# A change to a kernel

A Trainium2 kernel in Tile for eight cores. Each change is traced through the code before it is run; then its result is given, and at the end why.

## The inputs

From the reference program:

~~~python
D_MODEL = 2048
BATCH = 1
SEQ = 256
DEPTH = 2
N_MIXERS = 2
N_LAYERS_A = (DEPTH + 1) // 2
N_LAYERS_B = DEPTH // 2
CHUNK = 128
SGU_WIDTH = D_MODEL
SGU_GROUP = 128
SGU_HEADS = SGU_WIDTH // SGU_GROUP
SSM_WIDTH = D_MODEL
SSM_GROUP = 16
SSM_HEADS = SSM_WIDTH // SSM_GROUP
SSM_STATE = 64
DT_MIN = 1e-3
DT_MAX = 1e-1
FFN_HIDDEN = 5632
CONV_WIDTH = 3
EPS = 1e-6
kernel_name = 'hybrid_sgu_s5_convffn'
_first_inputs = setup_float32
~~~

The reference program's inputs, by name, type and shape, before any split over the cores:

~~~text
x: bfloat16 [1, 256, 2048]
norm_mix_g: bfloat16 [2, 2048]
norm_ffn_g: bfloat16 [2, 2048]
a_w_in: bfloat16 [1, 2048, 4096]
a_g_v: bfloat16 [1, 2048]
a_w_s: bfloat16 [1, 16, 128, 128]
a_b_s: bfloat16 [1, 16, 128]
a_w_out: bfloat16 [1, 2048, 2048]
b_w_in: bfloat16 [1, 2048, 2048]
b_a_re: bfloat16 [1, 128, 64]
b_a_im: bfloat16 [1, 128, 64]
b_log_dt: bfloat16 [1, 128]
b_b_re: bfloat16 [1, 128, 64, 16]
b_b_im: bfloat16 [1, 128, 64, 16]
b_c_re: bfloat16 [1, 128, 16, 64]
b_c_im: bfloat16 [1, 128, 16, 64]
b_d: bfloat16 [1, 2048]
b_w_glu: bfloat16 [1, 2048, 4096]
f_w_up: bfloat16 [2, 2048, 11264]
f_conv_w: bfloat16 [2, 3, 11264]
f_conv_b: bfloat16 [2, 11264]
f_w_down: bfloat16 [2, 5632, 2048]
final_g: bfloat16 [2048]
~~~

## The kernel

This version passes the check below. Parts that the changes do not touch are left out, as marked.

~~~python
import math
from concourse import mybir
import concourse.bass as bass
from concourse.masks import make_identity
BF = mybir.dt.bfloat16
F16 = mybir.dt.float16
F32 = mybir.dt.float32
I32 = mybir.dt.int32
ALU = mybir.AluOpType
ACTF = mybir.ActivationFunctionType
AX = mybir.AxisListType
ET = mybir.EngineType
# ... lines 13 to 15 left out
HID = 704
# ... lines 17 to 20 left out
def input_shard_spec():
    return {
        "a_g_v": (None, ALLAX),
        "a_w_s": (None, ALLAX, None, None),
        "a_b_s": (None, ALLAX, None),
# ... lines 26 to 37 left out
def kernel(tc, ins, outs):
    nc = tc.nc
    out = outs[0]
    V, S, P, T = nc.vector, nc.scalar, nc.gpsimd, nc.tensor
    with (
        tc.sbuf_pool(name="const", bufs=1) as cp,
        tc.sbuf_pool(name="work", bufs=2) as kp,
        tc.psum_pool(name="pmm", bufs=4) as pm,
        tc.psum_pool(name="pdn", bufs=4) as pd,
    ):
        def psm(shape, dt=F32, name="pm"):
            return pm.tile(shape, dt, name=name, tag="pm")
        def psd(shape, dt=F32, name="pd"):
            return pd.tile(shape, dt, name=name, tag="pd")
        def const(shape, dt, name):
            return cp.tile(shape, dt, name=name)
        def work(shape, dt, name, tag=None, bufs=2):
            return kp.tile(shape, dt, name=name, tag=tag or name, bufs=bufs)
        pid = nc.sync.partition_id()
        bufN = [const([128, 8, 2, 130], F16, f"bufN{h}") for h in range(4)]
        bufH = [[const([128, 8, 2, 128], BF, f"bufH{h}{s}") for s in range(3)] for h in range(2)]
        NST = 12
        gst = [const([128, 8, 1], F32, f"gst{i}") for i in range(NST)]
        shared = [*bufN, *bufH[0], *bufH[1], *gst]
# ... lines 62 to 66 left out
        idb = const([128, 128], BF, "idb")
        make_identity(nc, idb[:])
        idf = const([128, 128], F32, "idf")
        V.tensor_copy(idf[:], idb[:])
        idh = const([128, 128], F16, "idh")
        V.tensor_copy(idh[:], idb[:])
        onf = const([128, 128], F32, "onf")
        V.memset(onf[:], 1.0)
        gmd = const([128, 1], F32, "gmd")
        mhalf = const([128, 1], F32, "mhalf")
        V.memset(mhalf[:], -0.5)
        hm = [[const([128, 2, 128], BF, f"hm{h}{s}") for s in range(3)] for h in range(2)]
        for h in range(2):
            P.memset(hm[h][2][64:128, 1, :], 0.0)
        nmsg = [const([128, 2, 130], F16, f"nmsg{h}") for h in range(2)]
        P.memset(nmsg[0][:, :, 0:2], 0.0)
# ... lines 83 to 89 left out
        def carver(flat):
            at = [0]
            def carve(shape, dt):
# ... lines 93 to 100 left out
                names = "abcde"[:len(shape)]
                return a.rearrange(f"p ({' '.join(names)}) -> p {' '.join(names)}", **dict(zip(names, shape)))
            return carve
        in_upv = carver(upv[:].rearrange("p k c -> p (k c)"))
        in_dn = carver(dn[:].rearrange("p r i c -> p (r i c)"))
        pend = []
        def wload(dst, src, depth=4):
            i = nc.sync.dma_start(dst, src)
            if len(pend) >= depth:
                tc.add_manual_dep(i.ins, pend[-depth].ins.name, mybir.DependencyInfo(mybir.DependencyClass.Sync, mybir.DependencyReason.DATA), reason="paced weights")
            pend.append(i)
        kpc = lambda a: a.rearrange("(k p) c -> p k c", p=128)
        def load_up(l, depth, part=slice(0, 4)):
            wu = ins["f_w_up"]
            for dst, c0, n in ((up0[:, :, 0:256], 0, 256), (up0[:, :, 256:512], FH, 256), (upg, 256, 448), (upv, FH + 256, 448))[part]:
                for k0 in range(0, 16, 4):
                    wload(dst[:, k0:k0 + 4, :], kpc(wu[l, 128 * k0:128 * k0 + 512, bass.ds(pid * HID + c0, n)]), depth)
        def load_dn(l, depth):
            wd = ins["f_w_down"][l].rearrange("(r q) c -> q r c", r=8)
            for i in range(6):
                n = 128 if i < 5 else 64
                wload(dn[0:n, :, i, :], wd[128 * i:128 * i + n], depth)
        xin = ins["x"]
        xr = [in_upv([2048], BF) for h in range(2)]
        for h in range(2):
            nc.sync.dma_start(xr[h], xin[0, 128 * h:128 * h + 128, :])
        w_in = ins["a_w_in"]
        for c0, s0 in ((256, 2048), (0, 0)):
            for k0 in range(0, 16, 8):
                wload(wA[:, k0:k0 + 8, c0:c0 + 256], kpc(w_in[0, 128 * k0:128 * k0 + 1024, bass.ds(pid * 256 + s0, 256)]), 8)
        wload(wA[:, :, 512:768], kpc(ins["a_w_out"][0]), 8)
        gr4 = const([64, 128], BF, "gr4")
        for i, nm in enumerate(("norm_mix_g", "norm_ffn_g")):
            S.dma_start(gr4[32 * i:32 * i + 32, :], ins[nm][:].rearrange("l (k p) -> (l k) p", p=128))
        wsr = const([128, 2, 128], BF, "wsr")
# ... lines 136 to 143 stand in the diff
        P.dma_start(a3[:, 1, :], ins["b_a_im"][0].rearrange("(q e) p -> q (e p)", e=2))
        P.dma_start(ldt[:], ins["b_log_dt"][0].rearrange("(q e) -> q e", e=2))
        P.dma_start(gr[6:8, :], ins["b_d"][0, :].rearrange("(k p) -> k p", p=128))
        xsh = in_upv([2, 256], BF)
        braw = in_dn([2, 8, 16], BF)
        craw = in_dn([2, 2, 64], BF)
# ... lines 150 to 164 stand in the diff
            tc.manual_schedule(engines={ET.PE, ET.DVE, ET.Activation, ET.Pool}),
        ):
            nsem = [0]
            def allgather(dst, src, pat):
                sem = cc.sems[nsem[0]]
                nsem[0] += 1
                inc = cc.remote_dma_broadcast_einops(dst, src, remote_sem=sem, repeat=pat)
                cc.wait_inc(sem, inc, acquire=[dst])
            nst = [0]
            def gather_stat(st):
                g = gst[nst[0] % NST]
                nst[0] += 1
                allgather(g[:], st, "R p f -> S p R f")
                return g[:].rearrange("p r f -> p (r f)")
            def rsq(src, name, add_eps=True):
                if add_eps:
                    e = work([128, 1], F32, "rsqe")
                    V.tensor_scalar(e[:], src, 2048 * EPS, None, op0=ALU.add)
                    src = e[:]
                r = work([128, 1], F32, name)
                P.tensor_tensor(r[:], src, mhalf[:], op=ALU.pow)
                return r
            def bcast_cols(r, scale, pool=psd):
                dg = work([128, 128], F32, "dg", tag="m5", bufs=6)
                V.tensor_scalar(dg[:], idf[:], r, scale, op0=ALU.mult, op1=ALU.mult)
                ps = pool([128, 128], name="rb")
                T.matmul(ps[:], onf[:], dg[:], start=True, stop=True)
                return ps
            ga64 = const([64, 1], F32, "ga64")
            V.tensor_reduce(ga64[:], gr4[:], op=ALU.max, axis=AX.X, apply_absolute_value=True)
            ps = psm([1, 64])
            T.transpose(ps[:], ga64[:], idf[0:64, 0:64])
            ps16 = psm([128, 16], BF)
            T.transpose(ps16[:], gr4[0:16, :], idb[0:16, 0:16])
            g16 = const([128, 16], F32, "g16")
            V.tensor_copy(g16[:], ps16[:])
            gm1 = const([1, 4], F32, "gm1")
            V.tensor_reduce(gm1[:], ps[:].rearrange("p (g k) -> p g k", k=16), op=ALU.max, axis=AX.X)
            V.tensor_scalar(gm1[:], gm1[:], TINY, None, op0=ALU.max)
            ps = psm([128, 4])
            T.matmul(ps[:], onf[0:1, :], gm1[:], start=True, stop=True)
# ... lines 206 to 212 stand in the diff
                ss = work([128, 2], F32, "xss")
                j1 = plain(bufH[0][1])
                S.activation(j1[:, 0:1024], xr[h][:, 0:1024], ACTF.Square, accum_out=ss[:, 0:1])
                j2 = plain(bufH[0][2])
                V.scalar_tensor_tensor(j2[:, 0:1024], xr[h][:, 1024:2048], 1.0, xr[h][:, 1024:2048], op0=ALU.mult, op1=ALU.mult, accum_out=ss[:, 1:2])
                s1 = work([128, 1], F32, "xs1")
                V.scalar_tensor_tensor(s1[:], ss[:, 0:1], 2048 * EPS, ss[:, 1:2], op0=ALU.add, op1=ALU.add)
                r = rsq(s1[:], "xrr", False)
# ... lines 221 to 227 stand in the diff
                    S.activation(xn, xr[h][:, 512 * q:512 * q + 512], ACTF.Copy, scale=xsc[h][:])
                    ps = psd([128, 4, 128], F16)
# ... lines 230 to 241 stand in the diff
                for i in range(3):
                    T.transpose(ps[:, i, :], af[:, i, :], idf[0:8, 0:8])
                pr3 = const([128, 3, 8], F32, "pr3")
                V.tensor_copy(pr3[:], ps[:])
# ... lines 246 to 251 stand in the diff
                P.iota(mi32[:, 9:NM], pattern=[[8, 33]], base=-8, channel_multiplier=0)
                mul = const([128, NM], F32, "mul")
                V.tensor_copy(mul[:], mi32[:])
                MAGIC = 12582912.0
                def frac(dst, src, tmp):
                    V.tensor_scalar(tmp, src, MAGIC, None, op0=ALU.add)
                    V.tensor_scalar(tmp, tmp, -MAGIC, None, op0=ALU.add)
                    V.tensor_tensor(dst, src, tmp, op=ALU.subtract)
                sm = lambda nm: const([128, 8], F32, nm)
# ... lines 261 to 280 stand in the diff
                rotc = ang[:, 1, :, 9:NM]
                rneg = const([128, 8, 33], F32, "rneg")
                V.tensor_scalar(rneg[:], ang[:, 0, :, 9:NM], -1.0, None, op0=ALU.mult)
                rsn = (rneg[:], ang[:, 0, :, 9:NM])
                smul = const([128, 2, 8, 17], F32, "smul")
# ... lines 286 to 291 stand in the diff
                V.tensor_tensor(q1[:], li, li, op=ALU.mult)
                V.tensor_tensor(den[:], den[:], q1[:], op=ALU.add)
                V.reciprocal(den[:], den[:])
                V.tensor_scalar(am1[:], pw[:, 0, :, 1], -1.0, None, op0=ALU.add)
                V.tensor_tensor(q1[:], am1[:], lr, op=ALU.mult)
                V.tensor_tensor(q2[:], ai_, li, op=ALU.mult)
                V.tensor_tensor(q1[:], q1[:], q2[:], op=ALU.add)
                V.tensor_tensor(qr[:], q1[:], den[:], op=ALU.mult)
                V.tensor_tensor(q1[:], ai_, lr, op=ALU.mult)
# ... lines 301 to 307 stand in the diff
                V.tensor_tensor(bt[:, 0], braw[:, 0], b3(qr[:]), op=ALU.mult)
                V.tensor_tensor(bt[:, 1], braw[:, 1], b3(qi[:]), op=ALU.mult)
                V.tensor_tensor(bb[:, 0], bt[:, 0], bt[:, 1], op=ALU.subtract)
# ... lines 311 to 317 stand in the diff
                    V.tensor_reduce(mhp[:, e:e + 1], i4[:, :, e, :], op=ALU.add, axis=AX.XY)
                mpr = const([128, 4], F32, "mpr")
                V.tensor_reduce(mpr[:], idf[:].rearrange("p (q c) -> p q c", c=32), op=ALU.add, axis=AX.X)
                ce = const([128, 2, 2, 128], BF, "ce")
                ps = psm([128, 4, 128], BF)
                for ri in range(2):
                    for t in range(2):
                        cpad = work([128, 2, 64], BF, "cpad")
                        V.tensor_tensor(cpad[:], craw[:, ri, t, :].unsqueeze(1).to_broadcast([128, 2, 64]), mhp[:].unsqueeze(2).to_broadcast([128, 2, 64]), op=ALU.mult)
                        T.transpose(ps[:, 2 * ri + t, :], cpad[:].rearrange("p a b -> p (a b)"), idb[:])
                V.tensor_copy(ce[:].rearrange("p a b c -> p (a b) c"), ps[:])
                cu = in_kk([2, 8, 16], F32)
                ce5 = ce[:].rearrange("p r t (q e c) -> p r (t q) e c", e=2, c=16)
                for e in range(2):
                    for ri in range(2):
                        V.tensor_copy(cu[64 * e:64 * e + 64, ri], ce5[64 * e:64 * e + 64, ri, :, e, :])
                cen = const([128, 2, 128], BF, "cen")
                V.tensor_scalar(cen[:], ce[:, 1], -1.0, None, op0=ALU.mult)
                mhn = const([128, 2], F32, "mhn")
                V.tensor_scalar(mhn[:], mhp[:], -1.0, None, op0=ALU.mult)
                xe = const([128, 2, 8, 8, 32], BF, "xe")
                ye = const([128, 2, 8, 8, 32], BF, "ye")
                tab = xT5[:].rearrange("p r n t c -> p (r n t c)").bitcast(F32).rearrange("p (a n q c) -> p a n q c", a=2, n=8, q=8)
                def power_apply(dst, src, p0, neg):
                    bt4 = lambda a: a.unsqueeze(1).to_broadcast([128, 8, 8, 16])
                    pt4 = lambda ri: pw[:, ri, :, p0:p0 + 8].rearrange("p q n -> p n q").unsqueeze(3).to_broadcast([128, 8, 8, 16])
# ... lines 344 to 357 stand in the diff
                    for n in range(0, 8, 2):
                        ps = psm([128, 4, 128], BF)
# ... lines 360 to 366 stand in the diff
                        t = a % 2
                        xs = lambda ri: xe[:, ri, n + a // 2, 4 * t:4 * t + 4, :].rearrange("p q c -> p (q c)")
                        T.matmul(ps[:, a, :], xs(0), ce[:, 0, t, :], start=True, stop=False)
# ... lines 370 to 395 stand in the diff
            vt, vst, ut, ust = [], [], [], []
            for h in range(2):
                psv = psm([128, 256], name="psv")
                for k in range(16):
                    T.matmul(psv[:], xT[h][:, k, :], wA[:, k, 256:512], start=k == 0, stop=k == 15)
                v = in_dn([256], F32)
                S.activation(v[:], psv[:], ACTF.Gelu_apprx_tanh, scale=gmx[:, 0:1])
                st = work([128, 1], F32, "vst")
                vj = work([128, 256], F32, "vj", tag="t1k", bufs=5)
                S.activation(vj[:], v[:], ACTF.Square, accum_out=st[:])
                vst.append(gather_stat(st[:]))
# ... lines 407 to 412 stand in the diff
                u = in_dn([256], F32)
                S.activation(u[:], psu[:], ACTF.Gelu_apprx_tanh, scale=gmx[:, 0:1])
                ut.append(u)
                um = work([128, 1], F32, "um")
                V.tensor_reduce(um[:], u[:], op=ALU.max, axis=AX.X, apply_absolute_value=True)
                V.tensor_scalar(um[:], um[:], sbd[:], TINY, op0=ALU.mult, op1=ALU.max)
                ust.append(gather_stat(um[:]))
            wsT = const([128, 2, 128], BF, "wsT")
            ps = psm([128, 2, 128], BF)
            for i in range(2):
                T.transpose(ps[:, i, :], wsr[:, i, :], idb[:])
            V.tensor_copy(wsT[:], ps[:])
            P.affine_select(out=wsT[:], in_=wsT[:], pattern=[[0, 2], [1, 128]], compare_op=ALU.is_ge, fill=0.0, base=0, channel_multiplier=-1)
            for h in range(2):
                ps = psm([128, 2, 128], BF)
                for m in range(2):
# ... lines 429 to 434 stand in the diff
                vr = work([128, 256], F16, "vr", tag="m5", bufs=6)
                V.tensor_scalar(vr[:], vt[h][:], rv[:], SQD, op0=ALU.mult, op1=ALU.mult)
                bd = reduce1(nc, work, ust[h], ALU.max, "bd")
                f = work([128, 1], F32, "f")
                V.reciprocal(f[:], bd)
                V.tensor_scalar(ut[h][:], ut[h][:], f[:], US_TOP, op0=ALU.mult, op1=ALU.mult)
                ps = psm([128, 256], name="pss")
                for i in range(2):
                    T.matmul(ps[:, 128 * i:128 * i + 128], wsT[:, i, :], vr[:, 128 * i:128 * i + 128], start=True, stop=True)
                sg = work([128, 256], F32, "sg", tag="t1k", bufs=5)
                V.tensor_tensor(sg[:], ps[:], gvb[:], op=ALU.mult)
# ... lines 446 to 452 stand in the diff
                um = work([128, 2, 128], F16, "usm", tag="m5", bufs=6)
                S.copy(um[:], ps[:])
                allgather(usb[h], um[:], "R p m t -> S p R m t")
                ps = bcast_cols(bd, 1.0 / US_TOP)
# ... lines 457 to 464 stand in the diff
                T.transpose(ps[:, i, :], cwr[:, 128 * i:128 * i + 128], idb[0:16, 0:16])
            cw = const([128, 6, 2, 2, 4], F32, "cw")
            for l in range(2):
                V.tensor_copy(cw[:, :, l, :, 0:3], ps[:, :, 6 * l:6 * l + 6].rearrange("p i (v g) -> p i g v", g=2))
            V.tensor_copy(cw[:, :, :, :, 3], ps[:, :, 12:16].rearrange("p i (l g) -> p i l g", g=2))
            V.tensor_scalar(cw[:, :, :, 1, :], cw[:, :, :, 1, :], 0.5, None, op0=ALU.mult)
            for l in range(2):
                V.tensor_scalar(cw[:, :, l, :, 0:3], cw[:, :, l, :, 0:3], gmx[:, 2 * l + 1:2 * l + 2], None, op0=ALU.mult)
            cmx = const([128, 2, 4], F32, "cmx")
            for g in range(2):
                V.tensor_copy(cmx[64 * g:64 * g + 64], cw[64 * g:64 * g + 64, 5, :, g, :])
            stt, ghs = {}, {}
            def pub_stat(h, gi):
                sq = work([128, 2, 128], F32, "sq", tag="t1k", bufs=5)
                S.activation(sq[:], hres[:, h], ACTF.Square)
                ps = psd([128, 1], name="pst")
                for m in range(2):
                    T.matmul(ps[:], sq[:, m, :], onf[:, 0:1], start=m == 0, stop=m == 1)
                st = work([128, 1], F32, "hst")
                V.tensor_scalar(st[:], ps[:], 256 * EPS, None, op0=ALU.add)
                stt[h] = gather_stat(st[:])
                gh = work([128, 2, 128], F32, "gh")
                for m in range(2):
                    S.activation(gh[:, m, :], hres[:, h, m, :], ACTF.Copy, scale=gT[:, 2 * gi + m:2 * gi + m + 1])
                ghs[h] = gh
            def pub_msg(h, dst):
                r = rsq(reduce1(nc, work, stt[h], ALU.add, "hs1"), "hr", False)
                rb = bcast_cols(r[:], SQD)
                if h == 1:
                    V.tensor_copy(nmsg[1][:, :, 0:2], nmsg[0][:, :, 128:130])
                V.tensor_tensor(nmsg[h][:, :, 2:130], ghs[h][:], rb[:].unsqueeze(1).to_broadcast([128, 2, 128]), op=ALU.mult)
                allgather(dst[:], nmsg[h][:], "R p m t -> S p R m t")
            flat = lambda b: b[:].rearrange("p r m t -> p (r m) t")
            def a_out(h):
                ps = psm([128, 2, 128])
                w = usb[h].rearrange("p r m t -> p (r m) t")
                for m in range(2):
                    for k in range(16):
                        T.matmul(ps[:, m, :], wA[:, k, 512 + 128 * m:640 + 128 * m], w[:, k, :], start=k == 0, stop=k == 15)
# ... lines 504 to 509 stand in the diff
                    if i < 2:
                        wg, wv = up0[:, :, 128 * i:128 * i + 128], up0[:, :, 256 + 128 * i:384 + 128 * i]
                    else:
                        wg, wv = upg[:, :, 128 * i - 256:128 * i - 128], upv[:, :, 128 * i - 256:128 * i - 128]
                    ps = psm([128, 2, 130], name="pup")
                    for a, w in enumerate((wg, wv)):
                        for k in range(16):
                            T.matmul(ps[:, a, :], w[:, k, :], hn[:, k, :], start=k == 0, stop=k == 15)
                    zs = [(ps[:, a, :], cw[:, i, l, a, :]) for a in range(2)]
                else:
                    ps = psm([128, 130], name="pup")
                    for k in range(16):
# ... lines 522 to 546 stand in the diff
                    for m in range(2):
                        for r in range(8):
                            for i in range(2):
                                T.matmul(pss[m][:], dn[:, r, 2 * s + i, 128 * m:128 * m + 128], bufH[h][s][:, r, i, :],
                                         start=s == 0 and r == 0 and i == 0, stop=s == 2 and r == 7 and i == 1)
                for m in range(2):
                    V.tensor_tensor(hres[:, h, m, :], hres[:, h, m, :], pss[m][:], op=ALU.add)
            def ffn_down_tok(h):
                ps = psd([128, 256], name="pdt")
                for s in range(3):
                    for r in range(8):
                        for i in range(2):
# ... lines 559 to 565 stand in the diff
                for t in range(2):
                    for k in range(16):
                        T.matmul(ps[:, t, :], wA[:, k, 128 * t:128 * t + 128], hT[:, k, :], start=k == 0, stop=k == 15)
                u32 = work([128, 2, 128], F32, "u32")
                V.tensor_scalar(u32[:], ps[:], gmx[:, 2:3], None, op0=ALU.mult)
                ub = work([128, 2, 16, 8], BF, "ub", tag="m5", bufs=6)
                S.activation(ub[:].rearrange("p t k j -> p t (k j)"), ps[:], ACTF.Copy, scale=gmx[:, 2:3])
                sq = [psd([128, 2, 2, 16], name=f"sq{q}") for q in range(4)]
                for t in range(2):
                    for ri in range(2):
# ... lines 576 to 586 stand in the diff
                gg = work([128, 2, 8, 17], F32, "gg")
                if h == 0:
                    V.memset(sp[:, :, :, 0:1], 0.0)
                else:
                    V.tensor_copy(sp[:, :, :, 0:1], s5["g"][:, :, :, 16:17])
# ... lines 592 to 609 stand in the diff
            def s5_out(h):
                u32, yp, hb = s5[h]
                for t in range(2):
# ... lines 613 to 619 stand in the diff
                gy = work([128, 2, 128], BF, "gy", tag="m5", bufs=6)
                S.activation(gy[:], y[:], ACTF.Gelu_apprx_tanh)
                allgather(gyb[h], gy[:], "R p m t -> S p R m t")
            def glu(h):
                yT = gyb[h].rearrange("p r m t -> p (r m) t")
                pg = [psm([128, 2, 128], name=f"pg{gv}") for gv in range(2)]
                for gv in (1, 0):
                    for m in range(2):
                        for k in range(16):
                            c = 256 + 256 * gv + 128 * m
                            T.matmul(pg[gv][:, m, :], wA[:, k, c:c + 128], yT[:, k, :], start=k == 0, stop=k == 15)
                th = work([128, 2, 128], F32, "gth", tag="t1k", bufs=5)
                S.activation(th[:], pg[1][:], ACTF.Tanh, scale=0.5)
                fm = lambda a: a.rearrange("p m t -> p (m t)")
                V.scalar_tensor_tensor(fm(th[:]), fm(th[:]), 1.0, fm(pg[0][:]), op0=ALU.add, op1=ALU.mult)
                V.scalar_tensor_tensor(fm(hres[:, h]), fm(th[:]), 0.5, fm(hres[:, h]), op0=ALU.mult, op1=ALU.add)
            def to_tok(h):
                ps = psd([128, 2, 128], name="ptk")
                for m in range(2):
                    T.transpose(ps[:, m, :], hres[:, h, m, :], idf[:])
                S.copy(htok[:, h, :], ps[:].rearrange("p m t -> p (m t)"))
            def final(h):
                msg = work([128, 256], BF, "fmsg", tag="m5", bufs=6)
                V.tensor_copy(msg[:], htok[:, h, :])
                st = work([128, 1], F32, "fst")
                fj = work([128, 256], F32, "fj", tag="t1k", bufs=5)
                S.activation(fj[:], htok[:, h, :], ACTF.Square, accum_out=st[:])
                allgather(bufF[h], msg[:], "R p f -> S p R f")
                s1 = reduce1(nc, work, gather_stat(st[:]), ALU.add, "fs1")
# ... lines 649 to 666 stand in the diff
            load_dn(0, 3)
            wload(wA[:, :, 0:256], kpc(ins["b_w_in"][0]), 2)
            for gv in range(2):
# ... lines 670 to 678 stand in the diff
                if i == 4:
                    pub_msg(0, bufN[2])
                up_pair(0, 1, i)
            load_up(1, 2)
            s5["src"] = [bufN[2], bufN[3]]
            s5_in(0)
            ffn_down_T(1)
            load_dn(1, 2)
            pub_stat(1, 1)
            s5_out(0)
            pub_msg(1, bufN[3])
            s5_in(1)
            glu(0)
            pub_stat(0, 2)
            to_tok(0)
            s5_out(1)
            pub_msg(0, bufN[0])
# ... lines 696 to 702 stand in the diff
            for i in range(1, 6):
                up_pair(1, 0, i)
            for i in range(6):
                if i == 2:
                    ffn_down_tok(0)
                    final(0)
                up_pair(1, 1, i)
            ffn_down_tok(1)
            final(1)
def reduce1(nc, work, src, op, name):
    t = work([128, 1], mybir.dt.float32, name)
    nc.vector.tensor_reduce(t[:], src, op=op, axis=mybir.AxisListType.X)
    return t[:]
~~~

## The check

Each version is built for the chip and then run in the instruction-level simulator with its race detector on. The run must end, and the outputs must be finite and agree with the reference within bounds. A version can fail by a data race, a semaphore race, a deadlock, NaN or inf, wrong values, a read of memory that it has not written, or a refusal by the build. The simulator fills memory that was never written with NaN and refuses most reads of bytes that still belong to an earlier tile. Tile gives a tile its slot at its first write; tiles of one tag take their slots in the order in which the code first writes them, while other ready work may be reordered; a deadlock over slots is found when the kernel is built. The race detector takes semaphore waits and drains, with what follows from them, as order. Queue order serves between TensorE's matmuls and transposes, except in the row-tile case below; on another engine it does not order a compute instruction's write after an earlier compute instruction's read, whatever the distance. It also counts as data races, when nothing orders them, two engines on one PSUM bank and 32-partition quadrant, reads included; two matmuls from different row tiles of one tiling mode into one bank and quadrant; and two Pool instructions in which different Q7 cores both read or both write the same 16 partitions, the cores being counted from each operand's start partition. A wait on an engine's compute instruction covers its earlier compute instructions. Most reads of SBUF or PSUM bytes last written under another tensor's name are refused, padding included.

## Change 1, to the kernel above

~~~diff
--- before.py
+++ after.py
@@ -136,8 +136,9 @@
         S.dma_start(wsr[:], ins["a_w_s"][0].rearrange("h t s -> t h s"))
         gvb = const([128, 256], BF, "gvb")
         S.dma_start(gvb[:], ins["a_g_v"][0, :].partition_broadcast(128))
-        gr = const([10, 128], BF, "gr")
-        S.dma_start(gr[8:10, :], ins["a_b_s"][0])
+        gr = const([8, 128], BF, "gr")
+        bsr = const([2, 128], BF, "bsr")
+        S.dma_start(bsr[:], ins["a_b_s"][0])
         a3 = const([8, 2, 128], BF, "a3")
         ldt = const([8, 2], BF, "ldt")
         P.dma_start(a3[:, 0, :], ins["b_a_re"][0].rearrange("(q e) p -> q (e p)", e=2))
@@ -150,15 +151,15 @@
         cwr = const([16, 768], BF, "cwr")
         fcw, fcb = ins["f_conv_w"], ins["f_conv_b"]
         def late_loads():
-            pidp = nc.gpsimd.partition_id()
-            for i, (nm, l) in enumerate((("norm_ffn_g", 0), ("norm_mix_g", 1), ("norm_ffn_g", 1))):
-                P.dma_start(gr[2 * i:2 * i + 2, :], ins[nm][l, bass.ds(pidp * 256, 256)].rearrange("(k p) -> k p", p=128))
-            P.dma_start(xsh, xin[0, :, bass.ds(pidp * 256, 256)].rearrange("(h p) c -> p h c", p=128))
-            P.dma_start(cwr[0:12, 0:704], fcw[:].rearrange("l v (g c) -> (l v g) c", g=2)[:, bass.ds(pidp * HID, 704)])
-            P.dma_start(cwr[12:16, 0:704], fcb[:].rearrange("l (g c) -> (l g) c", g=2)[:, bass.ds(pidp * HID, 704)])
             for ri, nm in enumerate(("re", "im")):
                 P.dma_start(braw[:, ri], ins["b_b_" + nm][0].rearrange("(q e) p c -> (e p) q c", e=2))
                 P.dma_start(craw[:, ri], ins["b_c_" + nm][0].rearrange("(t g) c p -> (g c) t p", t=2))
+            pidp = nc.gpsimd.partition_id()
+            P.dma_start(xsh, xin[0, :, bass.ds(pidp * 256, 256)].rearrange("(h p) c -> p h c", p=128))
+            for i, (nm, l) in enumerate((("norm_ffn_g", 0), ("norm_mix_g", 1), ("norm_ffn_g", 1))):
+                P.dma_start(gr[2 * i:2 * i + 2, :], ins[nm][l, bass.ds(pidp * 256, 256)].rearrange("(k p) -> k p", p=128))
+            P.dma_start(cwr[0:12, 0:704], fcw[:].rearrange("l v (g c) -> (l v g) c", g=2)[:, bass.ds(pidp * HID, 704)])
+            P.dma_start(cwr[12:16, 0:704], fcb[:].rearrange("l (g c) -> (l g) c", g=2)[:, bass.ds(pidp * HID, 704)])
         load_up(0, 3, slice(0, 3))
         with (
             tc.collective(replica_groups=G8, shared_outs=[b[:] for b in shared], sems=48) as cc,
@@ -206,7 +207,7 @@
             gmx = const([128, 8], F32, "gmx")
             V.tensor_copy(gmx[:, 0:4].rearrange("p (l n) -> p n l", l=2), ps[:].rearrange("p (n l) -> p n l", n=2))
             V.reciprocal(gmx[:, 4:8], gmx[:, 0:4])
-            S.activation(gmd[:], onf[:, 0:1], ACTF.Gelu_apprx_tanh)
+            S.activation(gmd[:], onf[:, 0:1], ACTF.Exp)
             xT, xsc = [], []
             xns = [in_dn([512], F16) for _ in range(3)]
             for h in range(2):
@@ -221,7 +222,7 @@
                 rg = work([128, 1], F32, "xrg")
                 V.tensor_scalar(rg[:], r[:], gmx[:, 4:5], SQD, op0=ALU.mult, op1=ALU.mult)
                 xsc.append(rg)
-            def x_turn(h):
+            def x_turn(h, between=lambda q: None):
                 t = plain(bufH[h][0]).bitcast(F16).rearrange("p (k t) -> p k t", k=16)
                 for q in range(4):
                     xn = xns[(4 * h + q) % 3]
@@ -230,12 +231,14 @@
                     for i in range(4):
                         T.transpose(ps[:, i, :], xn[:, 128 * i:128 * i + 128], idh[:])
                     V.tensor_tensor(t[:, 4 * q:4 * q + 4, :], ps[:], g16[:, 4 * q:4 * q + 4].unsqueeze(2).to_broadcast([128, 4, 128]), op=ALU.mult)
+                    between(q)
                 xT.append(t)
+            s5 = {}
             def s5_prep():
                 xT5 = const([128, 2, 8, 2, 128], BF, "xT5")
                 kk = const([128, 8, 2, 128], BF, "kk")
                 in_kk = carver(kk[:].rearrange("p n t c -> p (n t c)"))
-                af = const([8, 3, 128], F32, "af")
+                af = in_dn([3, 128], F32)[0:8]
                 V.tensor_copy(af[:, 0:2, :], a3[:])
                 V.tensor_copy(af[:, 2, :].rearrange("q (e p) -> q e p", e=2), ldt[:].unsqueeze(2).to_broadcast([8, 2, 64]))
                 ps = psm([128, 3, 8])
@@ -246,6 +249,7 @@
                 lr, li = pr3[:, 0, :], pr3[:, 1, :]
                 dt = const([128, 8], F32, "dt")
                 S.activation(dt[:], pr3[:, 2, :], ACTF.Exp)
+                yield "dt"
                 NM = 9 + 33
                 mi32 = const([128, NM], I32, "mi32")
                 P.iota(mi32[:, 0:9], pattern=[[1, 9]], base=0, channel_multiplier=0)
@@ -261,20 +265,25 @@
                 dl, f0, tp8 = sm("dl"), sm("f0"), sm("tp8")
                 V.tensor_tensor(dl[:], dt[:], lr, op=ALU.mult)
                 V.tensor_tensor(f0[:], dt[:], li, op=ALU.mult)
+                yield "c"
                 V.tensor_scalar(f0[:], f0[:], 1.0 / (2 * math.pi), None, op0=ALU.mult)
+                yield "c"
                 frac(f0[:], f0[:], tp8[:])
+                yield "c"
                 ang = const([128, 2, 8, NM], F32, "ang")
                 tmpa = in_dn([2, 8, NM], F32)
                 V.tensor_tensor(ang[:, 0], f0[:].unsqueeze(2).to_broadcast([128, 8, NM]), mul[:].unsqueeze(1).to_broadcast([128, 8, NM]), op=ALU.mult)
+                yield "c"
                 V.tensor_scalar(ang[:, 1], ang[:, 0], 0.25, None, op0=ALU.add)
+                yield "c"
                 frac(ang[:], ang[:], tmpa)
-                yield
+                yield "c"
                 mag = const([128, 8, 9], F32, "mag")
                 V.tensor_tensor(mag[:], dl[:].unsqueeze(2).to_broadcast([128, 8, 9]), mul[:, 0:9].unsqueeze(1).to_broadcast([128, 8, 9]), op=ALU.mult)
                 S.activation(mag[:], mag[:], ACTF.Exp)
-                yield
+                yield "mag"
                 S.activation(ang[:], ang[:], ACTF.Sin, scale=6.2831850)
-                yield
+                yield "sin"
                 pw = const([128, 2, 8, 9], F32, "pw")
                 V.tensor_tensor(pw[:, 0], mag[:], ang[:, 1, :, 0:9], op=ALU.mult)
                 V.tensor_tensor(pw[:, 1], mag[:], ang[:, 0, :, 0:9], op=ALU.mult)
@@ -286,6 +295,7 @@
                 V.memset(smul[:], 0.0)
                 for ri in range(2):
                     V.tensor_copy(smul[:, ri, :, 1:17], mag[:, :, 8:9].to_broadcast([128, 8, 16]))
+                yield "pw"
                 den, am1, q1, q2, qr, qi = sm("den"), sm("am1"), sm("q1"), sm("q2"), sm("qr"), sm("qi")
                 ai_ = pw[:, 1, :, 1]
                 V.tensor_tensor(den[:], lr, lr, op=ALU.mult)
@@ -301,7 +311,7 @@
                 V.tensor_tensor(q2[:], am1[:], li, op=ALU.mult)
                 V.tensor_tensor(q1[:], q1[:], q2[:], op=ALU.subtract)
                 V.tensor_tensor(qi[:], q1[:], den[:], op=ALU.mult)
-                yield
+                yield "q"
                 bb = in_kk([2, 8, 16], F32)
                 bt = in_kk([2, 8, 16], F32)
                 b3 = lambda a: a.unsqueeze(2).to_broadcast([128, 8, 16])
@@ -311,7 +321,7 @@
                 V.tensor_tensor(bt[:, 0], braw[:, 1], b3(qr[:]), op=ALU.mult)
                 V.tensor_tensor(bt[:, 1], braw[:, 0], b3(qi[:]), op=ALU.mult)
                 V.tensor_tensor(bb[:, 1], bt[:, 0], bt[:, 1], op=ALU.add)
-                yield
+                yield "bb"
                 mhp = const([128, 2], F32, "mhp")
                 i4 = idf[:].rearrange("p (q e c) -> p q e c", e=2, c=16)
                 for e in range(2):
@@ -344,14 +354,15 @@
                     for ri in range(2):
                         ta, tb = tab[:, 0], tab[:, 1]
                         V.tensor_tensor(ta, bt4(src[:, 0]), pt4(ri), op=ALU.mult)
-                        yield
+                        yield "p"
                         V.tensor_tensor(tb, bt4(src[:, 1]), pt4(1 - ri), op=ALU.mult)
-                        yield
+                        yield "p"
                         V.tensor_tensor(ta, ta, tb, op=ALU.add if ri else ALU.subtract)
                         for e in range(2):
                             S.activation(dst[:, ri, :, :, 16 * e:16 * e + 16], ta, ACTF.Copy, scale=(mhn if neg and ri else mhp)[:, e:e + 1])
-                        yield
-                yield rotc, rsn, smul, xT5, kk, ye
+                        yield "p"
+                s5.update(zip(("rotc", "rsn", "smul", "xT5", "kk", "ye"), (rotc, rsn, smul, xT5, kk, ye)))
+                yield "ce"
                 yield from power_apply(xe, bb, 0, False)
                 yield from power_apply(ye, cu, 1, True)
                 for ri in range(2):
@@ -360,7 +371,7 @@
                         for a in range(4):
                             T.transpose(ps[:, a, :], xe[:, ri, n + a // 2, 4 * (a % 2):4 * (a % 2) + 4, :].rearrange("p q c -> p (q c)"), idb[:])
                         S.copy(xT5[:, ri, n:n + 2].rearrange("p n t c -> p (n t) c"), ps[:])
-                        yield
+                        yield "x"
                 for n in range(0, 8, 2):
                     ps = psm([128, 4, 128])
                     for a in range(4):
@@ -370,26 +381,29 @@
                         T.matmul(ps[:, a, :], xs(1), cen[:, t, :], start=False, stop=True)
                     V.tensor_tensor(kk[:, n:n + 2].rearrange("p n t (q c) -> p (n t) q c", c=32), ps[:].rearrange("p a (q c) -> p a q c", c=32),
                                     mpr[:].unsqueeze(1).unsqueeze(3).to_broadcast([128, 4, 4, 32]), op=ALU.mult)
-                    yield
+                    yield "k"
             prep = s5_prep()
             def step(n=1):
                 for _ in range(n):
                     next(prep, None)
+            def step_to(label):
+                while next(prep, label) != label:
+                    pass
+            step_to("dt")
+            x_turn(0, lambda q: step(2))
+            step_to("sin")
             late_loads()
-            x_turn(0)
-            ps = psm([128, 10], BF)
-            T.transpose(ps[:], gr[:], idb[0:10, 0:10])
-            gT = const([128, 10], F32, "gT")
-            V.tensor_copy(gT[:], ps[:])
-            for i in range(3):
-                V.tensor_scalar(gT[:, 2 * i:2 * i + 2], gT[:, 2 * i:2 * i + 2], gmx[:, 5 + i:6 + i], None, op0=ALU.mult)
+            ps = psm([128, 2], BF)
+            T.transpose(ps[:], bsr[:], idb[0:2, 0:2])
+            bsT = const([128, 2], F32, "bsT")
+            V.tensor_copy(bsT[:], ps[:])
             gvm = const([128, 2], F32, "gvm")
             V.tensor_reduce(gvm[:], gvb[:].rearrange("p (h d) -> p h d", h=2), op=ALU.max, axis=AX.X, apply_absolute_value=True)
             wl1 = const([128, 2], F32, "wl1")
             V.tensor_reduce(wl1[:], wsr[:], op=ALU.add, axis=AX.X, apply_absolute_value=True)
             V.scalar_tensor_tensor(wl1[:], wl1[:], 46.0, gvm[:], op0=ALU.mult, op1=ALU.mult)
             bab = const([128, 2], F32, "bab")
-            V.tensor_reduce(bab[:], gT[:, 8:10].unsqueeze(2), op=ALU.max, axis=AX.X, apply_absolute_value=True)
+            V.tensor_reduce(bab[:], bsT[:].unsqueeze(2), op=ALU.max, axis=AX.X, apply_absolute_value=True)
             V.tensor_tensor(wl1[:], wl1[:], bab[:], op=ALU.add)
             sbd = const([128, 1], F32, "sbd")
             V.tensor_reduce(sbd[:], wl1[:], op=ALU.max, axis=AX.X)
@@ -407,6 +421,9 @@
                 vt.append(v)
                 if h == 0:
                     x_turn(1)
+                    step_to("ce")
+                else:
+                    step(2)
                 psu = psm([128, 256], name="psu")
                 for k in range(16):
                     T.matmul(psu[:], xT[h][:, k, :], wA[:, k, 0:256], start=k == 0, stop=k == 15)
@@ -429,6 +446,7 @@
                     T.transpose(ps[:, m, :], xsh[:, h, 128 * m:128 * m + 128], idb[:])
                 V.tensor_copy(hres[:, h], ps[:])
             load_up(0, 3, slice(3, 4))
+            step(1)
             finv = []
             for h in range(2):
                 rv = rsq(reduce1(nc, work, vst[h], ALU.add, "vs1"), "rv")
@@ -446,7 +464,7 @@
                 us = work([128, 256], F16, "us", tag="m5", bufs=6)
                 for i in range(2):
                     sl = slice(128 * i, 128 * i + 128)
-                    V.scalar_tensor_tensor(us[:, sl], sg[:, sl], gT[:, 8 + i:9 + i], ut[h][:, sl], op0=ALU.add, op1=ALU.mult)
+                    V.scalar_tensor_tensor(us[:, sl], sg[:, sl], bsT[:, i:i + 1], ut[h][:, sl], op0=ALU.add, op1=ALU.mult)
                 ps = psm([128, 2, 128], F16, name="pst")
                 for i in range(2):
                     T.transpose(ps[:, i, :], us[:, 128 * i:128 * i + 128], idh[:])
@@ -457,8 +475,13 @@
                 fi = in_dn([128], F32)
                 S.copy(fi[:], ps[:])
                 finv.append(fi)
-            step(5)
-            rotc, rsn, smul, xT5, kk, ye = next(prep)
+                step(2)
+            ps = psm([128, 8], BF)
+            T.transpose(ps[:], gr[:], idb[0:8, 0:8])
+            gT = const([128, 8], F32, "gT")
+            V.tensor_copy(gT[:], ps[:])
+            for i in range(3):
+                V.tensor_scalar(gT[:, 2 * i:2 * i + 2], gT[:, 2 * i:2 * i + 2], gmx[:, 5 + i:6 + i], None, op0=ALU.mult)
             V.tensor_copy(cwr[:, 704:768], cwr[:, 640:704])
             ps = psm([128, 6, 16], BF)
             for i in range(6):
@@ -504,6 +527,10 @@
                 tmp = work([128, 2, 128], F32, "tmp", tag="t1k", bufs=5)
                 V.tensor_tensor(tmp[:], ps[:], finv[h].unsqueeze(1).to_broadcast([128, 2, 128]), op=ALU.mult)
                 V.tensor_tensor(hres[:, h], hres[:, h], tmp[:], op=ALU.add)
+            unfinished = []
+            def up_flush():
+                while unfinished:
+                    unfinished.pop()()
             def up_pair(l, h, i):
                 hn = flat(bufN[h])
                 if i < 5:
@@ -522,25 +549,31 @@
                         T.matmul(ps[0:64, :], upg[:, k, 384:448], hn[:, k, :], start=k == 0, stop=k == 15)
                         T.matmul(ps[64:128, :], upv[:, k, 384:448], hn[:, k, :], start=k == 0, stop=k == 15)
                     zs = [(ps[:], cmx[:, l, :])]
-                accs = []
-                for z, c in zs:
-                    acc = work([128, 128], F32, "acc", bufs=5)
+                accs = [work([128, 128], F32, "acc", bufs=6) for _ in zs]
+                for acc, (z, c) in zip(accs, zs):
                     S.activation(acc[:], z[:, 2:130], ACTF.Identity, scale=c[:, 2:3], bias=c[:, 3:4])
-                    V.scalar_tensor_tensor(acc[:], z[:, 1:129], c[:, 1:2], acc[:], op0=ALU.mult, op1=ALU.add)
-                    V.scalar_tensor_tensor(acc[:], z[:, 0:128], c[:, 0:1], acc[:], op0=ALU.mult, op1=ALU.add)
-                    accs.append(acc)
-                th = work([128, 128], F32, "th", bufs=2)
-                if i < 5:
-                    gate, val, tv, dst = accs[0][:], accs[1][:], th[:], hm[h][i // 2][:, i % 2, :]
-                else:
-                    vl = work([64, 128], F32, "vl")
-                    V.tensor_copy(vl[:], accs[0][64:128, :])
-                    gate, val, tv, dst = accs[0][0:64, :], vl[:], th[0:64, :], hm[h][2][0:64, 1, :]
+                for k in (1, 0):
+                    for acc, (z, c) in zip(accs, zs):
+                        V.scalar_tensor_tensor(acc[:], z[:, k:k + 128], c[:, k:k + 1], acc[:], op0=ALU.mult, op1=ALU.add)
+                th = work([128, 128], F32, "th", bufs=3)
+                n = 128 if i < 5 else 64
+                gate, tv = accs[0][0:n, :], th[0:n, :]
                 S.activation(tv, gate, ACTF.Tanh, scale=0.5)
-                V.scalar_tensor_tensor(tv, tv, 1.0, gate, op0=ALU.add, op1=ALU.mult)
-                V.tensor_tensor(dst, tv, val, op=ALU.mult)
-                if i % 2:
-                    allgather(bufH[h][i // 2][:], hm[h][i // 2][:], "R p m t -> S p R m t")
+                up_flush()
+                def finish():
+                    if i < 5:
+                        val = accs[1][:]
+                    else:
+                        vl = work([64, 128], F32, "vl")
+                        V.tensor_copy(vl[:], accs[0][64:128, :])
+                        val = vl[:]
+                    V.scalar_tensor_tensor(tv, tv, 1.0, gate, op0=ALU.add, op1=ALU.mult)
+                    V.tensor_tensor(hm[h][i // 2][0:n, i % 2, :], tv, val, op=ALU.mult)
+                    if i % 2:
+                        allgather(bufH[h][i // 2][:], hm[h][i // 2][:], "R p m t -> S p R m t")
+                unfinished.append(finish)
+                if i == 5:
+                    up_flush()
             def ffn_down_T(h):
                 pss = [psd([128, 128], name=f"pd{m}") for m in range(2)]
                 for s in range(3):
@@ -559,7 +592,6 @@
                             T.matmul(ps[:], bufH[h][s][:, r, i, :], dn[:, r, 2 * s + i, :],
                                      start=s == 0 and r == 0 and i == 0, stop=s == 2 and r == 7 and i == 1)
                 V.tensor_tensor(htok[:, h, :], htok[:, h, :], ps[:], op=ALU.add)
-            s5 = {}
             def s5_in(h):
                 ps = psm([128, 2, 128])
                 hT = flat(s5["src"][h])[:, :, 2:130]
@@ -576,11 +608,11 @@
                         for j in range(8):
                             for q in range(4):
                                 rr = slice(32 * q, 32 * q + 32)
-                                T.matmul(sq[q][:, ri, t, :], xT5[rr, ri, 7 - j, t, :], ub[rr, t, :, j], start=j == 0, stop=j == 7)
+                                T.matmul(sq[q][:, ri, t, :], s5["xT5"][rr, ri, 7 - j, t, :], ub[rr, t, :, j], start=j == 0, stop=j == 7)
                 yp = [psm([128, 16, 8], name=f"yp{t}") for t in range(2)]
                 for t in range(2):
                     for n in range(8):
-                        T.matmul(yp[t][:, :, n:8], kk[:, n, t, :], ub[:, t, :, 0:8 - n], start=n == 0, stop=False)
+                        T.matmul(yp[t][:, :, n:8], s5["kk"][:, n, t, :], ub[:, t, :, 0:8 - n], start=n == 0, stop=False)
                 t1 = work([128, 2, 8, 16], F32, "t1", bufs=1)
                 t2 = work([128, 2, 8, 16], F32, "t2", bufs=1)
                 sp = work([128, 2, 8, 17], F32, "sp", bufs=1)
@@ -592,18 +624,18 @@
                 c0 = 16 * h + 1
                 for q in range(4):
                     for ri in range(2):
-                        V.tensor_tensor(t1[:, ri, q::4, :], sq[q][:, ri], rotc[:, q::4, c0:c0 + 16], op=ALU.mult)
-                        V.tensor_tensor(t2[:, ri, q::4, :], sq[q][:, ri], rsn[ri][:, q::4, c0:c0 + 16], op=ALU.mult)
+                        V.tensor_tensor(t1[:, ri, q::4, :], sq[q][:, ri], s5["rotc"][:, q::4, c0:c0 + 16], op=ALU.mult)
+                        V.tensor_tensor(t2[:, ri, q::4, :], sq[q][:, ri], s5["rsn"][ri][:, q::4, c0:c0 + 16], op=ALU.mult)
                 for ri in range(2):
                     V.tensor_tensor(sp[:, ri, :, 1:17], t1[:, ri], t2[:, 1 - ri], op=ALU.add)
                 fl = lambda a: a[:].rearrange("p r q c -> p (r q c)")
-                V.tensor_tensor_scan(fl(gg), fl(smul), fl(sp), 0.0, ALU.mult, ALU.add)
+                V.tensor_tensor_scan(fl(gg), fl(s5["smul"]), fl(sp), 0.0, ALU.mult, ALU.add)
                 s5["g"] = gg
                 hb = work([128, 2, 8, 16], BF, "hb", tag="m5", bufs=6)
                 c0 = 16 * h
                 for ri in range(2):
-                    V.tensor_tensor(t1[:, ri], gg[:, ri, :, 0:16], rotc[:, :, c0:c0 + 16], op=ALU.mult)
-                    V.tensor_tensor(t2[:, ri], gg[:, ri, :, 0:16], rsn[ri][:, :, c0:c0 + 16], op=ALU.mult)
+                    V.tensor_tensor(t1[:, ri], gg[:, ri, :, 0:16], s5["rotc"][:, :, c0:c0 + 16], op=ALU.mult)
+                    V.tensor_tensor(t2[:, ri], gg[:, ri, :, 0:16], s5["rsn"][ri][:, :, c0:c0 + 16], op=ALU.mult)
                 for ri in range(2):
                     V.tensor_tensor(hb[:, ri], t1[:, ri], t2[:, 1 - ri], op=ALU.subtract)
                 s5[h] = (u32, yp, hb)
@@ -613,7 +645,7 @@
                     for j in range(8):
                         for ri in range(2):
                             for q in range(4):
-                                T.matmul(yp[t][32 * q:32 * q + 32, :, j], ye[:, ri, j, 4 * t + q, :], hb[:, ri, 4 * t + q, :], start=False, stop=j == 7 and ri == 1)
+                                T.matmul(yp[t][32 * q:32 * q + 32, :, j], s5["ye"][:, ri, j, 4 * t + q, :], hb[:, ri, 4 * t + q, :], start=False, stop=j == 7 and ri == 1)
                 y = work([128, 2, 128], F32, "y", tag="t1k", bufs=5)
                 for t in range(2):
                     V.scalar_tensor_tensor(y[:, t, :], u32[:, t, :], gT[:, 6 + t:7 + t], yp[t][:].rearrange("p k j -> p (k j)"), op0=ALU.mult, op1=ALU.add)
@@ -649,18 +681,18 @@
                 r = rsq(s1, "fr")
                 rs = work([128, 1], F32, "frs")
                 V.tensor_scalar(rs[:], r[:], SQD, None, op0=ALU.mult)
-                ot = xT5[:, h].rearrange("p n t c -> p (n t c)")
+                ot = s5["xT5"][:, h].rearrange("p n t c -> p (n t c)")
                 hff = bufF[h].rearrange("p r f -> p (r f)")
                 for q in range(4):
                     sl = slice(512 * q, 512 * q + 512)
                     V.scalar_tensor_tensor(ot[:, sl], hff[:, sl], rs[:], gfin[:, sl], op0=ALU.mult, op1=ALU.mult)
                     nc.sync.dma_start(out[0, 128 * h:128 * h + 128, sl], ot[:, sl])
+            step(2)
             for h in range(2):
                 a_out(h)
                 pub_stat(h, 0)
             step(3)
             pub_msg(0, bufN[0])
-            step(1)
             pub_msg(1, bufN[1])
             up_pair(0, 0, 0)
             P.memset(dn[64:128, :, 5, :], 0.0)
@@ -670,9 +702,9 @@
                 wload(wA[:, :, 256 + 256 * gv:512 + 256 * gv], kpc(ins["b_w_glu"][0, :, bass.ds(pid * 256 + 2048 * gv, 256)]), 2)
             for i in range(1, 6):
                 up_pair(0, 0, i)
-                step(1)
+                step(2)
             for i in range(6):
-                step(3)
+                step(2)
                 if i == 2:
                     ffn_down_T(0)
                     pub_stat(0, 1)
@@ -696,7 +728,7 @@
             glu(1)
             pub_stat(1, 2)
             to_tok(1)
-            gfin = ye[:, 0].rearrange("p a b c -> p (a b c)")
+            gfin = s5["ye"][:, 0].rearrange("p a b c -> p (a b c)")
             nc.sync.dma_start(gfin, ins["final_g"][:].partition_broadcast(128))
             up_pair(1, 0, 0)
             pub_msg(1, bufN[1])
~~~

### Trace

1. The hunks in order.
 - `gr` shrinks from 10 to 8 rows; `b_s` goes to a new `bsr` [2,128] BF.
 - `late_loads`: `braw`/`craw` DMAs come first, then `xsh`, `gr`, `cwr`.
 - `gmd` warm-up: Gelu becomes Exp.
 - `x_turn` takes a callback `between(q)`.
 - `s5 = {}` moves up; `af` is carved from `dn` instead of a const.
 - `s5_prep` yields labels, with more yields.
 - The tables go into `s5` instead of a yielded tuple.
 - New `step_to`; `step_to("dt")`, `x_turn(0, lambda q: step(2))`, `step_to("sin")`, and only then `late_loads()`.
 - `bsT` replaces `gT[:, 8:10]`; `gT` is built later from `gr`.
 - Step counts move in the v/u loop, the `finv` loop and the up loops.
 - `up_pair` defers its tail through `unfinished`; `acc` has 6 slots, `th` 3.
 - `s5_in`, `s5_out`, `final` and `gfin` read through `s5[...]`.

2. `bsr` and `gr`. `bsr` is written whole by `S.dma_start(bsr[:], ins["a_b_s"][0])`. `T.transpose(ps[:], bsr[:], idb[0:2, 0:2])` gives [128,2] BF into `psm([128, 2], BF)`, matching dtype. `gr` rows 0..5 come from `late_loads` (i = 0,1,2) and rows 6..7 from `b_d`, so 8 rows are covered. `bsT[:, i:i + 1]` has i = 0,1. `gT` is read at `8 + i` no longer, and 0..7 remain. `gT` is first used in `pub_stat`, after its new place. Closed.

3. `af` in `dn`. `in_dn([3, 128], F32)[0:8]` takes 1536 bytes per partition. With the `dn` row of 8·6·256 BF = 24576 bytes, the printed carves are `braw` 512, `craw` 512, `xns` 3072, `af` 1536, `tmpa` 2688, `v` 2048, `u` 2048, `fi` 1024: 13440 bytes. It fits. Columns 0:2 are written from `a3`, column 2 from `ldt`, on partitions 0..7, exactly what the transposes read. `load_dn(0, 3)` and the `dn` memset come after the last `finv` read in `a_out`. Closed.

4. The generator's yields by hand. `step_to("dt")` runs the first segment: `af`, transposes, `pr3`, `dt`, then `yield "dt"`; the returned label equals "dt" and the loop ends. After it the order is:
 - 1: `dl`, `f0` product, "c".
 - 2: `f0` times 1/(2π), "c".
 - 3: `frac(f0...)`, "c".
 - 4: `ang[:, 0]`, "c".
 - 5: `ang[:, 1]`, "c".
 - 6: `frac(ang...)`, "c".
 - 7: `mag` and its Exp, "mag".
 - 8: `S.activation(ang[:], ang[:], ACTF.Sin, ...)`, "sin".
 Then "pw", "q", "bb", "ce", twelve "p", eight "x", four "k".

5. `x_turn(0, lambda q: step(2))`. `between(q)` stands inside `for q in range(4)`. Trip q=0 takes yields 1,2; q=1 takes 3,4; q=2 takes 5,6; q=3 takes 7,8. So the generator is suspended at "sin" when `x_turn(0)` returns.

6. What does the next `step_to("sin")` do then? Its body is `while next(prep, label) != label: pass`. It tests the label only after advancing. The first `next` returns "pw", which is not "sin"; then "q", "bb", "ce", then "p" twelve times, "x" eight, "k" four. No second "sin" exists. Only exhaustion returns the default `label`, "sin", and ends the loop. So the build does not hang here, but the entire rest of `s5_prep` is emitted at this point, before `late_loads()`.

7. Which inputs does that remainder read? After "q", `V.tensor_tensor(bt[:, 0], braw[:, 0], b3(qr[:]), op=ALU.mult)` reads `braw`, and the `cpad` line reads `craw[:, ri, t, :]`. Their only printed writers are in `late_loads`: `P.dma_start(braw[:, ri], ...)` and `P.dma_start(craw[:, ri], ...)`. That call is the line after `step_to("sin")`. Could Tile order the read behind the later write? Dependencies follow the traced order, so the later DMA becomes a write after the read; the read has no producer. Could something else have filled those bytes? `braw` and `craw` are separate carves of `dn`, which lie beside `xns` and `af` and are not overlapped by them. `load_dn(0, 3)` and `P.memset(dn[64:128, :, 5, :], 0.0)` both come much later. The allocation lines of `dn` are left out, but the later memset of its pad rows gives no sign of an earlier fill. The first DVE read of `braw` therefore meets bytes never written.

8. What was intended is visible: `step_to("ce")` under `if h == 0` would have carried "pw" to "ce" after the loads. With the generator exhausted it returns at once, and every later `step(n)` is a no-op through `next(prep, None)`. Had the position been right, the 24 steps after "ce" would be met: 2+1+4+2+3+10 = 22, and the first trip of the second up loop gives 24, before `s5_in(0)`. The counts elsewhere thus close; only the `step_to("sin")` call goes wrong.

9. Deferred `up_pair` tail. At the peak, two `acc` of the current call and two of the unfinished one are live: 4 of 6. `th`: 2 of 3. `up_flush()` runs before the new `finish` is appended, so one closure waits at a time, and its `h`, `i`, `accs`, `tv`, `n` are the call's own. At i=5, `n` is 64 and `hm[h][2][0:64, 1, :]` is written as before, then flushed. The `allgather` at i=1 now issues in call i=2, and i=5 flushes before `ffn_down_T` reads `bufH`. No slot cycle arises. Closed.

10. `s5["..."]` readers: the dict is filled just before "ce", long before `s5_in`, `final` and `gfin`, so there is no key error to stop the build earlier. The `gmd` warm-up on Exp reads `onf`, already memset, and writes a [128,1] that has no printed reader. Closed.

11. Weighing. One fault stands, certain on every schedule: `step_to("sin")` passes its own label and drains the generator before `late_loads()`, so `braw` (then `craw`) is read with no earlier write. In the simulator those bytes are NaN fill. The cause met first is the read of unwritten memory, with NaN in `bb` as its direct result; an E report is the nearest alternative. The forecast is a failure by a read of memory never written.

Verdict before the run: it reads memory that it has not written, or goes out of bounds (chance of passing: 4 in 100).

### Result

The version read memory that it had not written, or went out of bounds.

~~~text
concourse.bass_interp.WorkerFailure: Worker process crashed during simulation: 1 (exit code 1), 3 (exit code 1), 4 (exit code 1), 5 (exit code 1), 6 (exit code 1), 7 (exit code 1), 8 (exit code 1)
Worker 1 raised RuntimeError: Attempt to read data for sbuf tensor dn_161 (id: 48) accessed memory that's uninitialized
(The other workers' errors are in this exception's `raised`, and on stderr.)
~~~

## Trying a fix

Steps 4 to 7 found this fault. The tensor `dn_161` (id 48) in worker 1's message is `dn`, from which `braw` and `craw` are carved. The repair must leave the generator suspended at "sin" when `late_loads()` runs; the four `step(2)` calls already do that.

~~~diff
--- before.py
+++ after.py
@@ -392,5 +392,4 @@
             step_to("dt")
             x_turn(0, lambda q: step(2))
-            step_to("sin")
             late_loads()
             ps = psm([128, 2], BF)
~~~

Without the extra call, `late_loads()` writes `braw` and `craw` before `step_to("ce")` emits "pw", "q", "bb" and "ce". The 24 later yields end on the first trip of the second up loop, before `s5_in(0)`. The tables are now emitted between other work, so a PSUM slot cycle or a stale carve could show there, as could a race from the deferred `up_pair` tails. The counts and the live tiles make that unlikely. Chance of passing: 88 in 100.

The patched version passed the check.

The run confirms the cure: with the extra call gone, `late_loads()` is traced before any read of `braw` or `craw`; no chip ran the patched version. "The repair must leave the generator suspended at "sin"" is too strong: "pw" or "q" would also do, since "bb" is the first segment that reads them. The patch gives up nothing of the change. Fewer advances in the `x_turn(0)` callback would also mend it.

## Why change 1 failed

The rule that decides the case is that a tile read takes its data from writes traced before it; a DMA traced later becomes a write after that read and cannot feed it. The refusal of the uninitialized bytes comes from the check, and the order from the code's own loop.

In the older passing kernel `late_loads()` stood ahead of `x_turn(0)` and of every printed advance of `prep`, so no step count could bring these reads ahead of their loads.

By the code, the result on a chip would be wrong too: VectorE would compute `bb` from whatever those SBUF bytes held before the loads (not run).

The trace in hindsight. Steps 5 and 6 decided it. Recounted, the 24 yields after "ce" (12 + 8 + 4), the 22 plus 2 steps, and the 13440 bytes of step 3 all hold; the patched version keeps those counts and passes.

Step 11 is false in "with NaN in `bb` as its direct result": the simulator raised at a read of `dn_161`, so that instruction gave no result.

Step 7 left a doubt about the unprinted lines, whether `dn` had been filled earlier; the message settles that the bytes read were uninitialized. Step 3's carve total also rests on the partly omitted `carver`. No second fault was named, and the passing run showed none.

To carry over. When a change drives a labelled generator both by counts and by a helper that advances before testing, count the yields to see whether the label has already been passed and no second one exists, since the helper then runs the generator to its end and traces every remaining segment ahead of the code that follows the call, loads included.
